# A change to a kernel

A Trainium2 kernel in raw Bass. Each change is traced through the code before it is run; then its result is given, and at the end why.

## The inputs

From the reference program:

~~~python
D_MODEL = 1024
BATCH = 1
SEQ = 256
DEPTH = 2
CHUNK = 64
Q_BLOCK = 128
EPS = 1e-6
N_MOD = 6
MLA_HEADS = 8
MLA_NOPE = 64
MLA_ROPE = 32
MLA_V = 64
Q_LORA = 256
KV_LORA = 128
ROPE_BASE = 10000.0
SB_HEADS = 8
SB_HEAD_DIM = 64
MLA_WIDTH = MLA_HEADS * MLA_V
SB_WIDTH = SB_HEADS * SB_HEAD_DIM
MIX_WIDTH = MLA_WIDTH + SB_WIDTH
IN_COLS = Q_LORA + KV_LORA + MLA_ROPE + 3 * SB_WIDTH
SPLIT_POINTS = (Q_LORA, Q_LORA + KV_LORA, Q_LORA + KV_LORA + MLA_ROPE,
                Q_LORA + KV_LORA + MLA_ROPE + SB_WIDTH,
                Q_LORA + KV_LORA + MLA_ROPE + 2 * SB_WIDTH)
D_FF = 2560
N_EXPERTS = 8
TOP_K = 2
D_FF_EXPERT = 3584
N_DENSE = (DEPTH + 1) // 2
N_MOE = DEPTH // 2
kernel_name = 'hymba_mla_stickbreaking_moe_adaln_chunk_causal'
_drawn_inputs = setup_inputs
def setup_inputs(seed: int = 0) -> dict:
    key = jax.random.key(seed)
    ks = jax.random.split(key, 24)
    f32 = jnp.float32
    def nrm(k, shape, scale):
        return jax.random.normal(k, shape, f32) * scale
    def gain(k, shape):
        return 1.0 + 0.1 * jax.random.normal(k, shape, f32)
    offset = jax.random.randint(ks[2], (BATCH, 1), 0, 64) * CHUNK
    positions = (offset + jnp.arange(SEQ, dtype=jnp.int32)[None, :]).astype(jnp.int32)
    return {
        'x': nrm(ks[0], (BATCH, SEQ, D_MODEL), 1.0),
        'c': nrm(ks[1], (BATCH, D_MODEL), 1.0),
        'positions': positions,
        'w_ada': nrm(ks[3], (DEPTH, D_MODEL, N_MOD * D_MODEL), 0.5 * D_MODEL ** -0.5),
        'b_ada': nrm(ks[4], (DEPTH, N_MOD * D_MODEL), 0.02),
        'g_mix': gain(ks[5], (DEPTH, D_MODEL)),
        'g_ffn': gain(ks[6], (DEPTH, D_MODEL)),
        'w_in': nrm(ks[7], (DEPTH, D_MODEL, IN_COLS), D_MODEL ** -0.5),
        'g_q_lat': gain(ks[8], (DEPTH, Q_LORA)),
        'w_uq': nrm(ks[9], (DEPTH, Q_LORA, MLA_HEADS * (MLA_NOPE + MLA_ROPE)), Q_LORA ** -0.5),
        'g_kv_lat': gain(ks[10], (DEPTH, KV_LORA)),
        'w_ukv': nrm(ks[11], (DEPTH, KV_LORA, MLA_HEADS * (MLA_NOPE + MLA_V)), KV_LORA ** -0.5),
        'g_grp_mla': gain(ks[12], (DEPTH, MLA_WIDTH)),
        'g_grp_sb': gain(ks[13], (DEPTH, SB_WIDTH)),
        'w_out': nrm(ks[14], (DEPTH, MIX_WIDTH, D_MODEL), MIX_WIDTH ** -0.5),
        'w_ff_gate': nrm(ks[15], (N_DENSE, D_MODEL, D_FF), D_MODEL ** -0.5),
        'w_ff_up': nrm(ks[16], (N_DENSE, D_MODEL, D_FF), D_MODEL ** -0.5),
        'w_ff_down': nrm(ks[17], (N_DENSE, D_FF, D_MODEL), D_FF ** -0.5),
        'w_router': nrm(ks[18], (N_MOE, D_MODEL, N_EXPERTS), D_MODEL ** -0.5),
        'b_router': nrm(ks[19], (N_MOE, N_EXPERTS), 0.01),
        'w_ex_gate': nrm(ks[20], (N_MOE, N_EXPERTS, D_MODEL, D_FF_EXPERT), D_MODEL ** -0.5),
        'w_ex_up': nrm(ks[21], (N_MOE, N_EXPERTS, D_MODEL, D_FF_EXPERT), D_MODEL ** -0.5),
        'w_ex_down': nrm(ks[22], (N_MOE, N_EXPERTS, D_FF_EXPERT, D_MODEL), D_FF_EXPERT ** -0.5),
        'g_final': gain(ks[23], (D_MODEL,)),
    }
def setup_inputs(seed=0):
    import zlib
    import numpy as np
    out = dict(_drawn_inputs(seed))
    spreads = {}
    factors = {'g_q_lat': 3.918, 'b_router': 7.861}
    for name, (base, spread) in spreads.items():
        noise = np.random.default_rng([zlib.crc32(name.encode()), seed]).standard_normal(out[name].shape)
        drawn = base * np.exp(spread * noise) if base else spread * noise
        out[name] = __import__('jax').numpy.asarray(drawn.astype(out[name].dtype))
    for name, factor in factors.items():
        out[name] = (out[name] * factor).astype(out[name].dtype)
    return out
~~~

## The kernel

This version passes the check below. Parts that the changes do not touch are left out, as marked.

~~~python
import math
from contextlib import ExitStack
from itertools import islice
import numpy as np
import concourse.bass as bass
from concourse import mybir
ALU = mybir.AluOpType
ACT = mybir.ActivationFunctionType
AX = mybir.AxisListType
F32 = mybir.dt.float32
F32R = mybir.dt.float32r
I32 = mybir.dt.int32
U32 = mybir.dt.uint32
P = 128
EPS = 1e-6
CHUNK = 64
MASKED = -1e30
ROPE_BASE = 10000.0
EXP_LN = "natural_log_exp_and_others"
ABSENT = 4096.0
# ... lines 21 to 27 stand in the diff
PI_IN = 3.1415925
def trunk_kernel(nc, x_in, c_in, positions, w_ada, b_ada, g_mix, g_ffn, w_in, g_q_lat, w_uq, g_kv_lat,
                 w_ukv, g_grp_mla, g_grp_sb, w_out, w_ff_gate, w_ff_up, w_ff_down, w_router, b_router,
                 w_ex_gate, w_ex_up, w_ex_down, g_final, out):
    L, D, _ = w_ada.shape
    T = x_in.shape[1]
    G = T // P
    KD = D // P
    QL, KVL = g_q_lat.shape[1], g_kv_lat.shape[1]
    MW, SW = g_grp_mla.shape[1], g_grp_sb.shape[1]
    HD = 64
    H = SW // HD
    QW = w_uq.shape[2] // H
    RO = QW - HD
    RH = RO // 2
    LAT = QL + KVL + RO
    FF = w_ff_gate.shape[2]
    E, FE = w_ex_gate.shape[1], w_ex_gate.shape[3]
    FC, EC = FF // 512, FE // 512
    assert (L, G, KD, H, E) == (2, 2, 8, 8, 8) and MW == H * HD and KVL == P and QL == 2 * P
    stream = []
    ends = {}
    POOL_SUMS = [(0, 6), (0, 7), (0, 8), (1, 10), (1, 11)]
    def end(name, use):
        ends[name] = sum(s[3] == use for s in stream)
    def k_rows(w, half, c0, n):
        return w[half * 512:(half + 1) * 512, c0:c0 + n].rearrange("(k p) n -> p k n", p=P)
    def add_ada(l, c, half):
        use = "pool" if (l, c) in POOL_SUMS else "dve"
        stream.append((k_rows(w_ada[l], half, c * 512, 512), 4, 512, use))
    def add_cols(name, w, c0, n):
        for half in range(2):
            stream.append((k_rows(w, half, c0, n), 4, n, "split"))
        end(name, "split")
    def add_ff(kind, c, half):
        if kind == "down":
            r0 = c * 512 + half * 256
            stream.append((w_ff_down[0][r0:r0 + 256, :].rearrange("(k p) n -> p k n", p=P), 2, 1024, "split"))
        else:
            w = w_ff_gate if kind == "gate" else w_ff_up
            stream.append((k_rows(w[0], half, c * 512, 512), 4, 512, "split"))
        if half == 1:
            end((kind, c), "split")
    def ffn_order(chunks):
        o = []
        for c in range(chunks):
            o += [("gate", c, 0), ("gate", c, 1), ("up", c, 0), ("up", c, 1)]
            if c > 0:
                o += [("down", c - 1, 0), ("down", c - 1, 1)]
        return o + [("down", chunks - 1, 0), ("down", chunks - 1, 1)]
    order = ffn_order(EC)
    ff_order = ffn_order(FC)
    chunks = [(0, c) for c in (0, 2, 1, 3, *range(4, 12))] + [(1, c) for c in (0, 1, 2, 3, 6, 7, 8, 9, 4, 5, 10, 11)]
    IN_FF = range(10, 20)
    ada_units = [(l, c, half) for l, c in chunks for half in range(2)]
    FF_FIRST = 3
    ff_ada = {j: 1 for j in range(FF_FIRST, len(ff_order) - 1) if j % 4}
    ff_ada[FF_FIRST] = 2
    for l in range(L):
        ada = iter(ada_units[8:2 * IN_FF.start] if l == 0 else ada_units[2 * IN_FF.stop:])
        def add_next_ada(n):
            for u in islice(ada, n):
                add_ada(*u)
        def add_half(w, c0, n, half):
            stream.append((k_rows(w, half, c0, n), 4, n, "split"))
        if l == 0:
            for u in ada_units[:4]:
                add_ada(*u)
            add_half(w_in[l], 0, LAT, 0)
            add_half(w_in[l], LAT + 2 * SW, SW, 0)
            add_ada(*ada_units[4])
            add_half(w_in[l], LAT, SW, 0)
            add_ada(*ada_units[5])
            add_half(w_in[l], LAT + SW, SW, 0)
            add_ada(*ada_units[6])
            add_ada(*ada_units[7])
            add_half(w_in[l], 0, LAT, 1)
            end(("lat", l), "split")
            add_half(w_in[l], LAT + 2 * SW, SW, 1)
            end(("v", l), "split")
# ... lines 108 to 122 left out
            stream.append((w_ukv[l].rearrange("(k p) n -> p k n", p=P), 1, 2 * MW, "pe"))
            end(("ukv", l), "pe")
            add_half(w_in[l], LAT + SW, SW, 1)
            end(("k", l), "split")
        else:
            add_half(w_in[l], LAT + SW, SW, 1)
            end(("k", l), "split")
            stream.append((w_ukv[l].rearrange("(k p) n -> p k n", p=P), 1, 2 * MW, "pe"))
            end(("ukv", l), "pe")
            add_next_ada(3)
        for c in range(2):
            for half in range(2):
                add_half(w_out[l], c * 512, 512, half)
                if (c, half) == (0, 0) and l == 0:
                    add_next_ada(1)
                if (c, half) == (1, 0):
                    add_next_ada(4 if l == 0 else 2)
            end(("out", l, c), "split")
        add_next_ada(2)
        if l == 0:
            n_ff = len(stream)
            done = 2 * IN_FF.start
            for j, u in enumerate(ff_order):
                add_ff(*u)
                for _ in range(ff_ada.get(j, 0)):
                    add_ada(*ada_units[done])
                    done += 1
            assert done == 2 * IN_FF.stop
            n_second = len(stream)
    N0 = len(stream)
    split_at = {}
    counts = {"split": 0, "pe": 0, "dve": 0, "pool": 0}
    for n, s in enumerate(stream):
        split_at[n] = counts[s[3]]
        counts[s[3]] += 1
    sums_of_dve = [r for r, c in enumerate(chunks) if c not in POOL_SUMS]
    units_of = {use: [n for n, s in enumerate(stream) if s[3] == use] for use in counts}
    S0 = counts["split"]
    NU = len(order)
    at = {u: j for j, u in enumerate(order)}
    def sb_heads(i):
        return [i, i + 2, i + 4, i + 6] if i < 2 else [4 * ((i - 2) // 2) + (i - 2) % 2 + a for a in (0, 2)]
    assert NU % RAW == 0 and NU % SPLIT == 0
    PAIRS = E // 2
    COLS = 6
    LAST = EC - 1
    TOGETHER = [tuple(range(c, min(c + 2, EC))) for c in range(0, EC, 2)]
    FINAL = len(TOGETHER) - 1
    assert len(TOGETHER) == 4 and len(TOGETHER[FINAL]) == 1
    def body_of(p):
        o = []
        for s, cs in enumerate(TOGETHER):
            n = 2 * len(cs)
            o += [(p, "L", kind, s, i) for kind in ("gate", "up") for i in range(n)]
            if s > 0:
                o += [(p, "S", "down", s - 1, i) for i in range(2 * len(TOGETHER[s - 1]))]
            elif p > 0:
                o += [(p - 1, "S", "down", FINAL, i) for i in range(2)]
            o += [(p, "S", kind, s, i) for kind in ("gate", "up") for i in range(n)]
            o += [(p, "L", "down", s, i) for i in range(n)]
        return o
    body = [body_of(p) for p in range(PAIRS)]
    ROW_ORDER = (0, 2, 1, 3)
    def turned_l(p, s, a):
        return 6 + a if (p, s) == (0, 0) else 3 if s == FINAL else 2 + a
    last_downs = [(PAIRS - 1, "S", "down", FINAL, i) for i in range(2)]
    body[PAIRS - 1] += last_downs
    number = {u: n for n, u in enumerate(u for b in body for u in b)}
    FIRST_BODY, BODY = len(body[0]), len(body[1])
    assert len(number) == E * NU and BODY == 2 * NU and BODY % RAW == 0 and FIRST_BODY == BODY - 2
    def by_row_pairs(v):
        return v.rearrange("p (a q k) -> p a k q", a=2, k=2)
    def in_blocks(v):
        return v.rearrange("p (a k q) -> p a k q", a=2, k=2)
    with ExitStack() as ctx:
        def sb(name, shape, dt=F32, where=None):
            return (where or ctx).enter_context(nc.sbuf_tensor(name, shape, dt))
        def sem(name):
            return ctx.enter_context(nc.semaphore(name))
        bank = [ctx.enter_context(nc.psum_tensor(f"bank{i}", [P, 512], F32)) for i in range(8)]
        raw = sb("raw", [P, RAW, UNIT])
        w_hi = sb("w_hi", [P, SPLIT, UNIT], F32R)
        w_lo = sb("w_lo", [P, SPLIT, UNIT], F32R)
# ... lines 206 to 213 stand in the diff
        sel_s = sb("sel_s", [P, G, P], where=mixed)
        sel_ts = sb("sel_ts", [P, T], F32R, where=mixed)
        mixed.close()
        gate_m = sb("gate_m", [P, D])
        gate_f = sb("gate_f", [P, D])
        early = ExitStack()
        q_t = sb("q_t", [QW, H, T], where=early)
        k_t = sb("k_t", [QW, H, T], where=early)
        early.close()
        late = ExitStack()
        more_hi = sb("more_hi", [P, UNIT], F32R, where=late)
        more_lo = sb("more_lo", [P, UNIT], F32R, where=late)
        late.close()
        h_hi = sb("h_hi", [P, KD, T], F32R)
        h_lo = sb("h_lo", [P, KD, T], F32R)
        ident = sb("ident", [P, P])
        ones = sb("ones", [P, P])
        from_here = sb("from_here", [P, P])
        before = sb("before", [P, P])
        strict = sb("strict", [P, T])
        chunked = sb("chunked", [P, T])
        shift = sb("shift", [P, P], F32R)
        slot_no = sb("slot_no", [P, P])
        cols1 = sb("cols1", [P, P])
        cols2 = sb("cols2", [P, 32])
        mod = sb("mod", [P, L, 2, 2, KD])
        modt = sb("modt", [P, 2, KD])
        squares = sb("squares", [P, 4])
        rstd = sb("rstd", [P, 4])
        cos2 = sb("cos2", [P, G, 1, RO])
        sin2 = sb("sin2", [P, G, 1, RO])
        summed = ExitStack()
        g_low = sb("g_low", [P, 2, 512], F32R, where=summed)
        u_low = sb("u_low", [P, 2, 512], F32R, where=summed)
        summed.close()
        ring_sum = sb("ring_sum", [P, 2, 512])
        final_gain = sb("final_gain", [P, D])
        wr = sb("wr", [P, KD, E])
        br = sb("br", [P, E])
        over = ExitStack()
        lat = sb("lat", [P, G, LAT], where=over)
        lat_t = sb("lat_t", [P, 3, T], where=over)
        v_sb = sb("v_sb", [P, G, SW], where=over)
        q_sbt = sb("q_sbt", [P, 4, T], where=over)
        k_sbt = sb("k_sbt", [P, 4, T], where=over)
        v_mla = sb("v_mla", [P, G, MW], where=over)
        probs = sb("probs", [P, 2, 512], where=over)
        probs_t = sb("probs_t", [P, 2, 512], where=over)
        neg_max = sb("neg_max", [P, 2 * H], where=over)
        sums = sb("sums", [P, 2 * H], where=over)
        recip = sb("recip", [P, 2 * H], where=over)
        rot = sb("rot", [P, 2, G, H, RO], where=over)
        rot_a, rot_b = rot[:, 0], rot[:, 1]
        sticks = rot[:, :, :, :, :].rearrange("p i g h c -> p i (g h c)")
        here = ExitStack()
        q_tok = sb("q_tok", [P, G, H, QW], where=here)
        k_tok = sb("k_tok", [P, G, H, QW], where=here)
        here.close()
        sub = ExitStack()
        zm = sb("zm", [P, 3, 512], where=sub)
        keep = sb("keep", [P, 4, 512], where=sub)
        sub.close()
        hf = sb("hf", [P, KD, T], where=over)
        over.close()
        ffn = ExitStack()
        act = sb("act", [P, 4, T], where=ffn)
        a_hi = sb("a_hi", [P, 2, 4, T], F32R, where=ffn)
        a_lo = sb("a_lo", [P, 2, 4, T], F32R, where=ffn)
        norm_only = ExitStack()
        hfn = sb("hfn", [P, KD, T], where=norm_only)
        norm_only.close()
        ff_sum = sb("ff_sum", [P, len(IN_FF), 512], where=ffn)
        ffn.close()
        moe = ExitStack()
        general = ExitStack()
        acc = sb("acc", [P, G, D], where=general)
        general.close()
        routed = ExitStack()
        ys_hi = sb("ys_hi", [P, D], F32R, where=routed)
        ys_lo = sb("ys_lo", [P, D], F32R, where=routed)
        routed.close()
# ... lines 295 to 302 left out
        scattered = ExitStack()
        gated_row = sb("gated_row", [P, 4, 512], where=scattered)
        scattered.close()
        ye_hi = sb("ye_hi", [P, D], F32R, where=moe)
        ye_lo = sb("ye_lo", [P, D], F32R, where=moe)
        sel = sb("sel", [P, G, P], where=moe)
        sel_t = sb("sel_t", [P, T], F32R, where=moe)
        logits = sb("logits", [P, G, E], where=moe)
        top = sb("top", [P, G, 8], where=moe)
        topi = sb("topi", [P, G, 8], U32, where=moe)
        topf = sb("topf", [P, G, 8], where=moe)
        hot = sb("hot", [P, G, 2, E], where=moe)
        tw = sb("tw", [P, G, 4], where=moe)
        chosen = sb("chosen", [P, G, E], where=moe)
        comb = sb("comb", [P, G, E], where=moe)
        place = sb("place", [P, 2 * E + 1, COLS], where=moe)
        order_i = sb("order_i", [P, E], I32, where=moe)
        now = sb("now", [P, 4], where=moe)
        now_s = sb("now_s", [P, 4], where=moe)
        w_slot = sb("w_slot", [P, 2], where=moe)
        w_before = sb("w_before", [P, G], where=moe)
        full = sb("full", [P, 1], where=moe)
        full_i = sb("full_i", [P, 1], I32, where=moe)
        moe.close()
        pre = ExitStack()
        rows1 = sb("rows1", [P, P], where=pre)
        rows2 = sb("rows2", [P, P], where=pre)
        pos_i = sb("pos_i", [P, G], I32, where=pre)
        pos_f = sb("pos_f", [P, G], where=pre)
        freq = sb("freq", [P, RH], where=pre)
        ang = sb("ang", [P, G, RH], where=pre)
        turns = sb("turns", [P, 2, G, RH], where=pre)
        rest = sb("rest", [P, 2, G, RH], where=pre)
        trig = sb("trig", [P, 2, G, RH], where=pre)
        pre.close()
        unit_in = [sem(f"unit_in{i}") for i in range(RAW)]
        c_first = sem("c_first"); small_in = sem("small_in"); pos_in = sem("pos_in"); x_in_s = sem("x_in_s")
        bias_in = sem("bias_in"); router_in = sem("router_in"); final_in = sem("final_in")
        hi_done = sem("hi_done"); lo_done = sem("lo_done")
        split_used = sem("split_used"); plain_used = sem("plain_used")
        consts = sem("consts"); c_silu = sem("c_silu"); cols_tp = sem("cols_tp"); cols_done = sem("cols_done")
        angles = sem("angles"); trig_done = sem("trig_done"); trig2 = sem("trig2")
        early_mod = sem("early_mod"); late_rows = sem("late_rows"); pool_turn = sem("pool_turn")
        vec_used = sem("vec_used"); pool_sums = sem("pool_sums"); pool_terms = sem("pool_terms"); crossed = sem("crossed"); mod_done = sem("mod_done"); gate_done = sem("gate_done")
        sq_done = sem("sq_done"); var_done = sem("var_done"); rstd_done = sem("rstd_done"); y_done = sem("y_done")
        h_tp = sem("h_tp"); hf_done = sem("hf_done"); h_done = sem("h_done")
        lat_done = sem("lat_done"); vsb_done = sem("vsb_done"); qk_done = sem("qk_done")
        z_ready = sem("z_ready"); zm_done = sem("zm_done"); ln_done = sem("ln_done"); keep_done = sem("keep_done")
        cs_ready = sem("cs_ready"); w_done = sem("w_done"); stick_done = sem("stick_done"); pv_done = sem("pv_done")
        osb_done = sem("osb_done")
        latn_done = sem("latn_done"); lat_tp = sem("lat_tp"); latt_done = sem("latt_done")
        kv_act = sem("kv_act"); qtok_done = sem("qtok_done"); vmla_done = sem("vmla_done"); qkrot_done = sem("qkrot_done")
        qk_tp = sem("qk_tp"); qt_act = sem("qt_act"); qt_dve = sem("qt_dve")
        s_ready = sem("s_ready"); max_done = sem("max_done"); p_done = sem("p_done"); p_tp = sem("p_tp")
        pt_done = sem("pt_done"); mpv_done = sem("mpv_done"); omla_done = sem("omla_done")
        first_part = sem("first_part")
        quarter_done = sem("quarter_done"); x_done = sem("x_done")
        silu_done = sem("silu_done"); a_done = sem("a_done")
        hfm_last = sem("hfm_last"); lg_ready = sem("lg_ready")
        rd_done = sem("rd_done"); re_done = sem("re_done"); ch_done = sem("ch_done"); pos_ready = sem("pos_ready")
        place_done = sem("place_done"); order_ready = sem("order_ready"); shift_ready = sem("shift_ready")
        gate_kept = sem("gate_kept"); up_kept = sem("up_kept"); gate_added = sem("gate_added"); up_added = sem("up_added"); fsilu = sem("fsilu")
        fact_done = sem("fact_done"); f_tp = sem("f_tp"); fhi_done = sem("fhi_done"); flo_done = sem("flo_done")
        sell_done = sem("sell_done"); sels_done = sem("sels_done"); now_done = sem("now_done")
        ym_tp = sem("ym_tp"); ym_done = sem("ym_done")
        hgl_ready = sem("hgl_ready"); hgl_high = sem("hgl_high"); hgl_done = sem("hgl_done")
        hgs_ready = sem("hgs_ready"); hgs_high = sem("hgs_high"); hgs_done = sem("hgs_done")
        tl_ready = sem("tl_ready"); tl_done = sem("tl_done"); ts_ready = sem("ts_ready"); ts_done = sem("ts_done")
        esilu = sem("esilu"); ea_done = sem("ea_done")
        e_tp = sem("e_tp"); ehi_done = sem("ehi_done"); elo_done = sem("elo_done")
        yel_done = sem("yel_done"); yll_done = sem("yll_done"); yes_done = sem("yes_done"); yls_done = sem("yls_done")
        sc_ready = sem("sc_ready"); acc_done = sem("acc_done"); row_added = sem("row_added"); row_gated = sem("row_gated")
        fin_acc = sem("fin_acc"); fin_x = sem("fin_x"); fin_y = sem("fin_y")
        x_sel = sem("x_sel"); x_hg_ready = sem("x_hg_ready"); x_high = sem("x_high"); x_hg = sem("x_hg")
        x_sw_tp = sem("x_sw_tp"); x_sw = sem("x_sw"); x_silu = sem("x_silu"); x_ea = sem("x_ea"); x_tp = sem("x_tp")
        x_ehi = sem("x_ehi"); x_elo = sem("x_elo"); x_ye = sem("x_ye"); x_yl = sem("x_yl"); x_sc = sem("x_sc")
        x_acc = sem("x_acc"); x_now = sem("x_now"); x_zero = sem("x_zero"); x_added = sem("x_added")
        out_done = sem("out_done")
        act_own = sem("act_own"); dve_own = sem("dve_own"); pool_own = sem("pool_own")
        ONE_LAYER = 3
        block = ctx.enter_context(nc.Block())
# ... lines 384 to 391 stand in the diff
        def _(sp):
            def wait_freed(old):
                use, count = stream[old][3], split_at[old] + 1
                if use == "split":
                    sp.wait_ge(lo_done, count)
                elif use == "pe":
                    sp.wait_ge(plain_used, count)
                elif use == "dve":
                    sp.wait_ge(vec_used, count)
                else:
                    sp.wait_ge(pool_sums, 4 * count)
            def load(n):
                if n >= RAW:
                    old = n - RAW
                    wait_freed(old)
                sp.dma_start(unit_view(n), stream[n][0]).then_inc(unit_in[n % RAW], 16)
            sp.dma_start(rows2[0:8, :], c_in.rearrange("b (r p) -> (b r) p", p=P)).then_inc(c_first, 16)
            for n in range(2):
                load(n)
            sp.dma_start(x[:, :, :], x_in[0].rearrange("(g p) d -> p g d", p=P)).then_inc(x_in_s, 16)
            bias = lambda l, part: b_ada[l:l + 1, part * D:(part + 1) * D].to_broadcast([P, D])
            for n in range(2, N0):
                if n == 17:
                    for part, t in ((2, gate_m), (5, gate_f)):
                        sp.dma_start(t[:, :], bias(0, part)).then_inc(bias_in, 16)
                if n == n_ff + 8:
                    sp.wait_ge(x_done, 4)
                    sp.dma_start(gate_m[:, :], bias(1, 2)).then_inc(bias_in, 16)
                if n == n_second + RAW + 1:
                    sp.wait_ge(x_done, 8)
                    sp.dma_start(gate_f[:, :], bias(1, 5)).then_inc(bias_in, 16)
                load(n)
            def load_expert_unit(n, kind, c, half, e):
                slot = n % RAW
                if kind == "down":
                    r0 = c * 512 + half * 256
                    src = w_ex_down[0, bass.ds(e, 1), r0:r0 + 256, :].rearrange("o (p k) n -> p (o k) n", p=P)
                    dst = raw[:, slot, :].rearrange("p (k n) -> p k n", k=2)
                else:
                    w = w_ex_gate if kind == "gate" else w_ex_up
                    src = w[0, bass.ds(e, 1), half * 512:(half + 1) * 512, c * 512:(c + 1) * 512].rearrange(
                        "o (k p) n -> p (o k) n", p=P)
                    dst = raw[:, slot, :].rearrange("p (k n) -> p k n", k=4)
                sp.dma_start(dst, src).then_inc(unit_in[slot], 16)
            def load_wide_unit(n, kind, s, i, e):
                slot = n % RAW
                w = w_ex_gate if kind == "gate" else w_ex_up
                src = w[0, bass.ds(e, 1), i * 256:(i + 1) * 256, s * 1024:(s + 1) * 1024].rearrange(
                    "o (k p) n -> p (o k) n", p=P)
                sp.dma_start(raw[:, slot, :].rearrange("p (k n) -> p k n", k=2), src).then_inc(unit_in[slot], 16)
            def load_pair_unit(n, kind, s, i, e):
                if kind == "down":
                    load_expert_unit(n, kind, TOGETHER[s][i // 2], i % 2, e)
                elif s == FINAL:
                    load_expert_unit(n, kind, LAST, i, e)
                else:
                    load_wide_unit(n, kind, s, i, e)
            sp.dma_start(wr[:, :, :], w_router[0].rearrange("(k p) e -> p k e", p=P)).then_inc(router_in, 16)
            sp.dma_start(br[:, :], b_router[0:1, :].to_broadcast([P, E])).then_inc(router_in, 16)
            def expert_at(q, least):
                sp.wait_ge(order_ready, 2)
                return sp.value_load(order_i[0:1, bass.ds(q, 1)], min_val=least, max_val=E - 1)
            narrow = []
            for n, (_, who, kind, s, i) in enumerate(body[0]):
                if n < RAW:
                    wait_freed(N0 + n - RAW)
                else:
                    sp.wait_ge(lo_done, S0 + n - RAW + 1)
                if who == "S" and not narrow:
                    narrow.append(expert_at(1, 1))
                load_pair_unit(N0 + n, kind, s, i, 0 if who == "L" else narrow[0])
            with sp.Fori(1, PAIRS) as p:
                wide, narrow, old = expert_at(p * 2, 1), expert_at(p * 2 + 1, 1), expert_at(p * 2 - 1, 1)
                for j, (q, who, kind, s, i) in enumerate(body[1]):
                    sp.wait_ge(lo_done, p * BODY + (S0 + FIRST_BODY - BODY + j - RAW + 1))
                    load_pair_unit(N0 + FIRST_BODY + j, kind, s, i, old if q == 0 else wide if who == "L" else narrow)
            narrow = expert_at(2 * PAIRS - 1, 1)
            for u in last_downs:
                sp.wait_ge(lo_done, S0 + number[u] - RAW + 1)
                load_pair_unit(N0 + number[u], "down", FINAL, u[4], narrow)
# ... lines 472 to 486 left out
        def _(pool):
# ... lines 488 to 538 left out
            for j, n in enumerate(units_of["pool"]):
# ... lines 540 to 542 left out
                for k in range(4):
                    ck = cols2[:, 4 * half + k:4 * half + k + 1]
                    if half == 0 and k == 0:
                        ins = pool.tensor_scalar(pool_sum[:, i, :], w[:, k, :], ck, None, ALU.mult)
                    else:
                        done = 8 * i + 4 * half + k
                        pool.wait_ge(pool_sums, done)
                        pool.tensor_scalar(pool_sum[:, 5, :], w[:, k, :], ck, None, ALU.mult).then_inc(pool_terms, 1)
                        pool.wait_ge(pool_terms, done - i)
                        ins = pool.tensor_tensor(pool_sum[:, i, :], pool_sum[:, i, :], pool_sum[:, 5, :], ALU.add)
                    ins.then_inc(pool_sums, 1)
        @block.scalar
        def _(act_e):
# ... lines 556 to 560 left out
            def hi(s):
# ... lines 562 to 564 left out
                if s >= SPLIT:
                    act_e.wait_ge(split_used, s - SPLIT + 1)
                act_e.activation(w_hi[:, s % SPLIT, 0:words], raw[:, n % RAW, 0:words], ACT.Copy).then_inc(hi_done, 1)
# ... lines 568 to 584 left out
            def pair_hi_of(n):
                hi_of(n, pair_hi[n % PAIR_SPLIT], 16 * ((N0 + n) // RAW + 1), S0 + max(n - PAIR_SPLIT + 1, 0))
# ... lines 587 to 910 left out
            def rest_of_expert(q):
# ... lines 912 to 917 left out
                for j, u in enumerate(order):
                    kind, c, half = u
                    hi_of(j, w_hi[:, j % SPLIT, :], q * (16 * NU // RAW) + 16 * ((N0 + E * NU + j) // RAW + 1),
                          q * NU + (S0 + E * NU + max(j - SPLIT + 1, 0)))
# ... lines 922 to 953 left out
        def _(dve):
# ... lines 955 to 959 left out
            def lo(s):
# ... lines 961 to 963 left out
                dve.tensor_tensor(w_lo[:, s % SPLIT, 0:words], raw[:, n % RAW, 0:words],
                                  w_hi[:, s % SPLIT, 0:words].bitcast(F32), ALU.subtract).then_inc(lo_done, 1)
# ... lines 966 to 1279 left out
            def pair_lo_of(n):
                i = n % PAIR_SPLIT
                lo_of(n, pair_hi[i], pair_lo[i], S0 + n + 1)
# ... lines 1283 to 1555 left out
            def rest_of_expert(q):
# ... lines 1557 to 1566 left out
                for j, u in enumerate(order):
                    kind, c, half = u
                    lo_of(j, w_hi[:, j % SPLIT, :], w_lo[:, j % SPLIT, :], q * NU + (S0 + E * NU + j + 1))
# ... lines 1570 to 1617 left out
        def _(pe):
# ... lines 1619 to 1629 left out
            def across(r, b, c0=None, fresh=True):
# ... lines 1631 to 1633 left out
                else:
                    i = POOL_SUMS.index(chunks[r])
                    pe.wait_ge(pool_sums, 8 * i + 8)
                    src = pool_sum[:, i, :]
# ... lines 1638 to 1645 left out
            def split_unit():
                n = units_of["split"][s[0]]
                _, k, cols, _ = stream[n]
                sl = s[0] % SPLIT
# ... lines 1650 to 1652 left out
                return f(w_hi), f(w_lo)
# ... lines 1654 to 2006 left out
            def pair(p):
                def unit(u):
# ... lines 2009 to 2011 left out
                    f = lambda w: w[n % PAIR_SPLIT].rearrange("p (k n) -> p k n", k=k)
                    return f(pair_hi), f(pair_lo)
# ... lines 2014 to 2215 left out
            def rest_of_expert(q):
                def unit(u):
                    j = at[u]
                    pe.wait_ge(lo_done, q * NU + (S0 + E * NU + j + 1))
                    sl = j % SPLIT
                    k = 2 if u[0] == "down" else 4
                    f = lambda w: w[:, sl, :].rearrange("p (k n) -> p k n", k=k)
                    return f(w_hi), f(w_lo)
# ... lines 2224 to 2296 left out
~~~

## The check

Each version is built for the chip and then run in the instruction-level simulator with its race detector on. The run must end, and the outputs must be finite and agree with the reference within bounds. A version can fail by a data race, a semaphore race, a deadlock, NaN or inf, wrong values, a read of memory that it has not written, or a refusal by the build. The simulator fills memory that was never written with NaN and refuses most reads of bytes that still belong to an earlier tile. The race detector takes semaphore waits and drains, with what follows from them, as order. Queue order serves between TensorE's matmuls and transposes, except in the row-tile case below; on another engine it does not order a compute instruction's write after an earlier compute instruction's read, whatever the distance. It also counts as data races, when nothing orders them, two engines on one PSUM bank and 32-partition quadrant, reads included; two matmuls from different row tiles of one tiling mode into one bank and quadrant; and two Pool instructions in which different Q7 cores both read or both write the same 16 partitions, the cores being counted from each operand's start partition. A wait on an engine's compute instruction covers its earlier compute instructions. Most reads of SBUF or PSUM bytes last written under another tensor's name are refused, padding included.

## Change 1, to the kernel above

~~~diff
--- before.py
+++ after.py
@@ -21,7 +21,7 @@
 RAW = 7
 HALF = 64
 SPLIT = 3
-PAIR_SPLIT = 5
+PAIR_SPLIT = 4
 UNIT = 2048
 TURN = (6.28125, float(np.float32(0.0019350051879882812)), float(2 * np.pi - 6.28125 - 0.0019350051879882812))
 ROUND = 12582912.0
@@ -206,8 +206,6 @@
         unused = ExitStack()
         pool_sum = sb("pool_sum", [P, 6, 512], where=unused)
         unused.close()
-        fifth_hi = sb("fifth_hi", [P, UNIT], F32R)
-        fifth_lo = sb("fifth_lo", [P, UNIT], F32R)
         x = sb("x", [P, G, D])
         y = sb("y", [P, G, D])
         mixed = ExitStack()
@@ -384,8 +382,8 @@
         def unit_view(n):
             _, k, cols, _ = stream[n]
             return raw[:, n % RAW, 0:k * cols].rearrange("p (k n) -> p k n", k=k)
-        pair_hi = [w_hi[:, i, :] for i in range(SPLIT)] + [more_hi[:, :], fifth_hi[:, :]]
-        pair_lo = [w_lo[:, i, :] for i in range(SPLIT)] + [more_lo[:, :], fifth_lo[:, :]]
+        pair_hi = [w_hi[:, i, :] for i in range(SPLIT)] + [more_hi[:, :]]
+        pair_lo = [w_lo[:, i, :] for i in range(SPLIT)] + [more_lo[:, :]]
         def unit_wait(eng, n):
             eng.wait_ge(unit_in[n % RAW], 16 * (n // RAW + 1))
         @block.sync
~~~

### Trace

1. Hunk by hunk.
   - Hunk 1: `PAIR_SPLIT` goes from 5 to 4, changing the ring index and reuse waits of the expert weight splits.
   - Hunk 2: `fifth_hi` and `fifth_lo`, each [P, 2048] F32R, are removed just after `unused.close()`.
   - Hunk 3: `pair_hi` and `pair_lo` lose their fifth entry.

2. Ring of four. `pair_hi[n % PAIR_SPLIT]` has indices 0 to 3: three `w_hi` slots and `more_hi`. The lists have 3 + 1 = 4 entries, so no index runs out. At n = 0 and n = 3 the reuse wait is `S0 + max(n - 4 + 1, 0)` = S0. At n = 4 it is S0 + 1, the release of unit 0, whose slot unit 4 takes. At n = 223 (E * NU = 224 units, NU being 28) it is S0 + 220, the release of unit 219, also in slot 3. The PE side uses the same `n % PAIR_SPLIT`.

3. Can four slots starve the PE? Units are released one by one through the S0 + n - 3 threshold, but the pair's PE consumption lines are left out. How many units it holds before releasing one cannot be seen. Loop bodies hold 56 units from the second pair on and 54 in the first. 56 % 4 = 0, as a slot fixed inside a `Fori` body needs; under five, 56 % 5 = 1. The last pair's `Fori` trip starts at number 54 + 56p - 56, always the same residue mod 4. The slots are consistent.

4. Space. Removal frees 2 * 8192 = 16384 bytes per partition. No growth, so no refusal on space from the top-level stack.

5. What did the removed tensors sit over? `pool_sum = sb("pool_sum", [P, 6, 512], where=unused)` takes 6 * 512 * 4 = 12288 bytes, and `unused.close()` gives them back. The next allocations reuse those bytes. Before, those were `fifth_hi` (0 to 8191) and `fifth_lo` (8192 to 16383), so the overlay covered the 12288 bytes with tensors named only in the pair rings. Now `x = sb("x", [P, G, D])` comes first: 2 * 1024 * 4 = 8192 bytes, then `y` of the same size. Slots 0 to 3 of `pool_sum` now cover all of `x`, and slots 4 and 5 cover bytes 0 to 4095 of `y`, which is `y[:, 0, :]`. Slot 5 is `y[:, 0, 512:1024]`.

6. Are `x` and `y` live while Pool writes? `x` is loaded right after units 0 and 1 with `then_inc(x_in_s, 16)`. It is the residual: `sp.wait_ge(x_done, 4)` and `x_done, 8` stand at later layer stages. Pool writes `pool_sum[:, i, :]` for chunks (0,6), (0,7), (0,8), (1,10), (1,11). Chunk (0,6) is `ada_units` 12 and 13, streamed in layer 0, whose iterator takes `ada_units[8:20]`. Seven of those twelve come with or after the w_out loads, so unit 12 (the fifth) falls before them and unit 13 next to `add_half(w_out...)`. Lifetimes overlap.

7. First Pool trip, j = 0, i = 0, half 0. At k = 0, `pool.tensor_scalar(pool_sum[:, i, :], ...)` writes `x[:, 0, 0:512]`. At k = 1, `pool_sum[:, 5, :]` is written over `y[:, 0, 512:1024]`, then added into slot 0. Half 1 repeats with four terms. Later, i = 1 to 3 destroy the rest of `x`, and i = 4 hits `y[:, 0, 0:512]`.

8. Does any wait order this against users of `x` and `y`? The printed Pool waits are `pool_sums` and `pool_terms`, both Pool's own; lines 540 to 542 are left out. The initial norm's reads of `x` may be ordered through the load chain: `wait_freed` waits `lo_done`, and reused split slots depend on earlier use. That does not order later accesses. `across` waits `pool_sums` to read finished sums, and `wait_freed` waits it before reusing raw slots; neither waits for readers of `x` or `y`. The attention, transpose and residual lines are left out, so the exact colliding pair cannot be named. Nothing printed makes Pool hold off for their work, and the old overlay needed none.

9. If some pair happens to be ordered, what follows? A residual read of `x[:, 0, 0:512]` after Pool's write finds bytes last written under `pool_sum`, which is refused, and the old residual is lost. So ordering does not rescue the version; it only moves the failure from a race to an ownership refusal.

10. Remaining places: the `rest_of_expert` code uses `SPLIT` and `w_hi` directly, untouched. No other overlay is anchored to the removed names; the later tensors shift together.

11. Forecast. The ring change is consistent, but the removal drops `x` and `y` under Pool's sums. Failure is near certain. Pool's writes running beside layer 0 attention and residual work, with no wait between, make a data race the likeliest first report; a refused read under another name is the close second.

Verdict before the run: it fails with a data race (chance of passing: 3 in 100).

### Result

The version failed with a data race.

~~~text
RaceCondition: Single-core race (core 0)
WRITE(y) without proper synchronization with prior op WRITE(pool_sum) which is Pool instruction #96, but this WRITE is only synchronized with Pool instructions through #58.
Prior Instruction I-1632 :  PL TensorScalarPtr wait:S[pool_sums]>=19 out=[dt.float32@pool_sum_set+2560:[[3072, 128], [1, 512]]] in=[dt.float32@raw_set+3584:[[14336, 128], [1, 512]], dt.float32@cols2_set+3:[[32, 128], [1, 1]]] op0=AluOpType.mult reverse0=False op1=AluOpType.bypass reverse1=False apply_transpose=False is_tensor_scalar_addr=False is_scalar_tensor_tensor=False is_tensor_tensor_scan=False negate_second_output=False  update:S[pool_terms]++1
Current Instruction I-4359 : DVE TensorCopy wait:S[pv_done]>=6 out=[dt.float32@y_set+512:[[2048, 128], [1, 512]]] in=[dt.float32@bank2_set:[[512, 128], [1, 512]]]  update:S[osb_done]++1
~~~

## Trying a fix

Steps 5 and 7 found it. Pool's `pool_sum` write at +2560 is slot 5, i = 2, half 0, k = 3 (`pool_sums` >= 19). The DVE's `y` copy at +512 takes the same bytes, synchronised only through Pool instruction #58, not #96. The sums need their own bytes.

~~~diff
--- before.py
+++ after.py
@@ -204,7 +204,5 @@
         w_hi = sb("w_hi", [P, SPLIT, UNIT], F32R)
         w_lo = sb("w_lo", [P, SPLIT, UNIT], F32R)
-        unused = ExitStack()
-        pool_sum = sb("pool_sum", [P, 6, 512], where=unused)
-        unused.close()
+        pool_sum = sb("pool_sum", [P, 6, 512])
         x = sb("x", [P, G, D])
         y = sb("y", [P, G, D])
~~~

With 12288 bytes of its own, `pool_sum` no longer meets `x` or `y`, and every later tensor keeps its relative place. The stack stays 4096 bytes per partition below the original, so space should hold. The remaining risk is the ring of four, which this race may have hidden: left-out Scalar, Vector or Tensor lines may need a fifth split unit before a release, which would deadlock. The printed ring arithmetic is sound, so a pass is more likely. Chance of passing: 77 in 100.

The patched version passed the check.

The pass confirms that separate bytes for `pool_sum` clear the reported race, and that the ring of four holds in the simulator; the patched version was not run on a chip. The patch cures the fault and adds no wait. It gives up 12288 of the 16384 bytes that the change freed, so 4096 bytes per partition remain saved. The forecast's worry about left-out lines needing a fifth split unit was a guess, and the run does not bear it out.

## Why change 1 failed

The deciding rule, from the message and the check, is that writes by two engines to the same bytes need an order between them. Before the change, the fifth slot of the expert pair rings lay over the sums and kept `x` and `y` clear of them. A chip would be harmed: the Trainium skill's architecture page calls unsynchronised access to one memory a real hazard, and here scratch terms can replace attention output.

The trace in hindsight. Step 5 decided it, with step 7 naming slot 5 over `y[:, 0, 512:1024]`.

Step 2 is false in "E * NU = 224 units, NU being 28": `ffn_order(7)` gives 28 + 14 = 42, so 336 units; the last is n = 335, waiting on S0 + 332 for unit 331.

Step 3 is false in "56 units from the second pair on and 54 in the first": 84 in the second and third, 86 in the last with its `last_downs`, and 82 in the first. Its "56 % 5 = 1" should be 84 % 5 = 4, and its start formula should be 82 + 84(p - 1). 84 % 4 = 0, so its residue finding survives. Its claim that a slot fixed inside a `Fori` body needs that residue does not bear on the pair rings: the printed `Fori` is the load loop, whose slots go by `RAW`, the waits of `pair_hi_of` and `pair_lo_of` carry no loop term, and the kernel with five slots passed although 84 % 5 = 4.

Steps 3 and 8 left open what rested on left-out lines. The result settles step 8's missing pair, and the patched version's pass settles step 3's question whether four slots starve the PE. Step 7's overwrite of `x` was not reported; the patched version does not have it.

To carry over. When a change removes a tensor allocated just after a closed stack, recompute which tensors now fall on the released bytes, and check whether the closed stack's tensor is still written or read while they are in use.
